# A change to a kernel

A Trainium2 kernel in Tile. Each change is traced through the code before it is run; then its result is given, and at the end why.

## The reference

~~~python
import jax, jax.numpy as jnp
from jax import lax
import numpy as np
D_MODEL = 1024
BATCH = 1
SEQ = 1024
DEPTH = 1
GRID_W = 64
D_MIX = D_MODEL
D_CONV = D_MIX // 2
D_ATTN = D_MIX - D_CONV
HEAD_DIM = 64
N_HEADS = D_ATTN // HEAD_DIM
CONV_WIDTH = 31
NA_ROWS = 8
NA_COLS = 16
D_FF = -(-8 * D_MODEL // (3 * 256)) * 256
D_IN = 2 * D_CONV + 3 * D_ATTN
EPS = 1e-6
kernel_name = "hybrid_conformer_conv_neighbourhood_attn_block"
def rms_norm(x, g):
    xf = x.astype(jnp.float32)
    y = xf * lax.rsqrt(jnp.mean(xf * xf, axis=-1, keepdims=True) + EPS)
    return (y * g.astype(jnp.float32)).astype(x.dtype)
def layer_norm(x, g, b):
    xf = x.astype(jnp.float32)
    mu = jnp.mean(xf, axis=-1, keepdims=True)
    xc = xf - mu
    y = xc * lax.rsqrt(jnp.mean(xc * xc, axis=-1, keepdims=True) + EPS)
    return (y * g.astype(jnp.float32) + b.astype(jnp.float32)).astype(x.dtype)
def conformer_conv(a, gate, dw_kernel, dw_bias, ln_g, ln_b):
    u = a * jax.nn.sigmoid(gate)
    pad = CONV_WIDTH // 2
    y = lax.conv_general_dilated(
        u, dw_kernel[:, None, :], window_strides=(1,), padding=[(pad, pad)],
        dimension_numbers=("NWC", "WIO", "NWC"), feature_group_count=u.shape[-1])
    y = y + dw_bias
    y = layer_norm(y, ln_g, ln_b)
    return jax.nn.silu(y)
def neighbourhood_attention(q, k, v, rpb):
    B, S, H, Dh = q.shape
    rows = S // GRID_W
    kh = min(NA_ROWS, rows)
    kw = NA_COLS
    qg = q.reshape(B, rows, GRID_W, H, Dh)
    kg = k.reshape(B, rows, GRID_W, H, Dh)
    vg = v.reshape(B, rows, GRID_W, H, Dh)
    cols = jnp.arange(GRID_W)
    col_start = jnp.clip(cols - kw // 2, 0, GRID_W - kw)
    col_idx = col_start[:, None] + jnp.arange(kw)[None, :]
    col_bias_idx = col_idx - cols[:, None] + (NA_COLS - 1)
    scale = Dh ** -0.5
    def row_block(r):
        row_start = jnp.clip(r - kh // 2, 0, rows - kh)
        q_r = lax.dynamic_index_in_dim(qg, r, axis=1, keepdims=False)
        k_rows = lax.dynamic_slice_in_dim(kg, row_start, kh, axis=1)
        v_rows = lax.dynamic_slice_in_dim(vg, row_start, kh, axis=1)
        k_win = k_rows[:, :, col_idx]
        v_win = v_rows[:, :, col_idx]
        s = jnp.einsum("bqhd,brqchd->bhqrc", q_r, k_win,
                       preferred_element_type=jnp.float32) * scale
        row_bias_idx = row_start + jnp.arange(kh) - r + (NA_ROWS - 1)
        bias = rpb[:, row_bias_idx][:, :, col_bias_idx]
        s = s + jnp.transpose(bias, (0, 2, 1, 3))[None].astype(jnp.float32)
        p = jax.nn.softmax(s, axis=(-2, -1))
        return jnp.einsum("bhqrc,brqchd->bqhd", p.astype(v_win.dtype), v_win)
    out = lax.map(row_block, jnp.arange(rows))
    return jnp.moveaxis(out, 0, 1).reshape(B, S, H * Dh)
def setup_inputs(seed: int = 0) -> dict:
    key = jax.random.key(seed)
    ks = jax.random.split(key, 16)
    f32 = jnp.float32
    n = lambda k, shape, s: (jax.random.normal(k, shape, f32) * s).astype(f32)
    return {
        "x": n(ks[0], (BATCH, SEQ, D_MODEL), 1.0),
        "norm1_g": 1.0 + n(ks[1], (DEPTH, D_MODEL), 0.02),
        "w_in": n(ks[2], (DEPTH, D_MODEL, D_IN), D_MODEL ** -0.5),
        "q_norm_g": 1.0 + n(ks[3], (DEPTH, HEAD_DIM), 0.02),
        "k_norm_g": 1.0 + n(ks[4], (DEPTH, HEAD_DIM), 0.02),
        "rpb": n(ks[5], (DEPTH, N_HEADS, 2 * NA_ROWS - 1, 2 * NA_COLS - 1), 0.1),
        "dw_kernel": n(ks[6], (DEPTH, CONV_WIDTH, D_CONV), CONV_WIDTH ** -0.5),
        "dw_bias": n(ks[7], (DEPTH, D_CONV), 0.02),
        "conv_ln_g": 1.0 + n(ks[8], (DEPTH, D_CONV), 0.02),
        "conv_ln_b": n(ks[9], (DEPTH, D_CONV), 0.02),
        "w_out": n(ks[10], (DEPTH, D_MIX, D_MODEL), D_MIX ** -0.5),
        "norm2_g": 1.0 + n(ks[11], (DEPTH, D_MODEL), 0.02),
        "w_gate": n(ks[12], (DEPTH, D_MODEL, D_FF), D_MODEL ** -0.5),
        "w_up": n(ks[13], (DEPTH, D_MODEL, D_FF), D_MODEL ** -0.5),
        "w_down": n(ks[14], (DEPTH, D_FF, D_MODEL), D_FF ** -0.5),
    }
def reference(x, norm1_g, w_in, q_norm_g, k_norm_g, rpb, dw_kernel, dw_bias,
              conv_ln_g, conv_ln_b, w_out, norm2_g, w_gate, w_up, w_down):
    B, S, _ = x.shape
    splits = [D_CONV, 2 * D_CONV, 2 * D_CONV + D_ATTN, 2 * D_CONV + 2 * D_ATTN]
    for l in range(DEPTH):
        h = rms_norm(x, norm1_g[l])
        z = h @ w_in[l]
        a, gate, q, k, v = jnp.split(z, splits, axis=-1)
        conv_out = conformer_conv(a, gate, dw_kernel[l], dw_bias[l],
                                  conv_ln_g[l], conv_ln_b[l])
        q = rms_norm(q.reshape(B, S, N_HEADS, HEAD_DIM), q_norm_g[l])
        k = rms_norm(k.reshape(B, S, N_HEADS, HEAD_DIM), k_norm_g[l])
        v = v.reshape(B, S, N_HEADS, HEAD_DIM)
        attn_out = neighbourhood_attention(q, k, v, rpb[l])
        mix = jnp.concatenate([conv_out, attn_out], axis=-1)
        x = x + mix @ w_out[l]
        h = rms_norm(x, norm2_g[l])
        x = x + (jax.nn.silu(h @ w_gate[l]) * (h @ w_up[l])) @ w_down[l]
    return x
_drawn_inputs = setup_inputs
def setup_inputs(seed=0):
    import zlib
    import numpy as np
    out = dict(_drawn_inputs(seed))
    spreads = {}
    factors = {'norm1_g': 5.151,
     'q_norm_g': 8.0,
     'k_norm_g': 8.0,
     'rpb': 5.783,
     'dw_bias': 11.391,
     'conv_ln_g': 19.796,
     'conv_ln_b': 19.197,
     'norm2_g': 4.093}
    for name, (base, spread) in spreads.items():
        noise = np.random.default_rng([zlib.crc32(name.encode()), seed]).standard_normal(out[name].shape)
        drawn = base * np.exp(spread * noise) if base else spread * noise
        out[name] = __import__('jax').numpy.asarray(drawn.astype(out[name].dtype))
    for name, factor in factors.items():
        out[name] = (out[name] * factor).astype(out[name].dtype)
    return out
~~~

## The kernel

This version passes the check below. Parts that the changes do not touch are left out, as marked.

~~~python
import numpy as np
import concourse.bass as bass
import concourse.tile as tile
from concourse import bacc, bass_utils, mybir
F32 = mybir.dt.float32
F32R = mybir.dt.float32r
I32 = mybir.dt.int32
AF = mybir.ActivationFunctionType
OP = mybir.AluOpType
PSUM = bass.MemoryType.PSUM
P = 128
D = 1024
S = 1024
KB = D // P
DC = 512
NH = 8
HD = 64
CW = 31
FF = 2816
FB = FF // P
EPS = 1e-6
NEG = -1e30
GW = 64
AR = 12
SIDE = ((16, 17, 18, 19, 20, 21, 22),) * 2 + ((16, 17, 18, 19, 20, 21, 22, 23, 24),) + (tuple(range(16, 28)),)
WIN = ((0, 24, 8), (8, 32, 0), (24, 32, 0), (40, 24, 0))
def layout(v):
# ... lines 28 to 35 left out
    pairs = [(k, d) for k in range(2) for d in range(2)]
    w4, g4 = [np.stack(w) for w in ([wq[k, d] for k, d in pairs], [gs[:, d, :, k] for k, d in pairs])]
    wd = f["w_down"].reshape(FB, P, D)
    par = np.concatenate([
# ... lines 40 to 47 left out
    out = {
# ... lines 49 to 52 left out
        "w4": w4.reshape(4, P, 2048),
        "g4": g4.reshape(4, P, 2048),
        "gu": gu.reshape(FB, 2, P, KB * P),
        "wd": wd,
# ... lines 57 to 61 left out
def body(tc, a):
    from contextlib import ExitStack
    with ExitStack() as ctx:
        build(ctx, tc, a)
def build(ctx, tc, a):
    nc = tc.nc
    pe, act, dve, pool = nc.tensor, nc.scalar, nc.vector, nc.gpsimd
    sb = ctx.enter_context(tc.tile_pool(name="sb", bufs=1))
    ps = ctx.enter_context(tc.tile_pool(name="ps", bufs=1, space=PSUM))
    ctx.enter_context(tc.manual_schedule())
    dr = ctx.enter_context(tc.tile_pool(name="dr", bufs=1, space=bass.MemoryType.DRAM))
    def T(tag, shape, bufs, name, dt=F32):
        return sb.tile(shape, dt, tag=tag, bufs=bufs, name=name)
    def G(name, dt=F32):
        return T("G", [P, 1024], 22, name, dt)
    def R(name):
        return T("R", [P, 1024], 3, name)
    def H(name, dt=F32):
        return T("H", [P, 4096], 6, name, dt)
    def ST(name, dt=F32):
        return T("st", [P, 512], 5, name, dt)
    def SM(name, n=8):
        return T("sm", [P, 8], 16, name)[:, :n]
    def lr(w):
        return w[:, :512], w[:, 512:]
    def mm(name):
        return ps.tile([P, 512], F32, tag="mm", bufs=4, name=name)
    def tp(name):
        return ps.tile([P, 512], F32, tag="tp", bufs=2, name=name)
    def cv(name):
        return ps.tile([P, 1024], F32, tag="cv", bufs=1, name=name)
    def split(hi, lo, src, sub=(pool,)):
        act.copy(hi, src)
        n = src.shape[-1] // len(sub)
        for i, eng in enumerate(sub):
            sl = slice(i * n, (i + 1) * n)
            eng.tensor_tensor(*[w[..., sl] for w in (lo, src, hi.bitcast(F32))], OP.subtract)
    def mac(acc, l, r, start, stop):
        (lh, ll), (rh, rl) = l, r
        pe.matmul(acc, lh, rh, start=start, stop=False, skip_group_check=True)
        pe.matmul(acc, lh, rl, start=False, stop=False, skip_group_check=True)
        pe.matmul(acc, ll, rh, start=False, stop=stop, skip_group_check=True)
    woven = []
    def weave():
        if woven:
            woven.pop(0)()
    def unravel():
        while woven:
            weave()
    chunks, raws = [], {}
    pos = [0, 0]
    def want(src, name, dst, sub=(pool,)):
        chunks.append((src, name, dst, sub))
    def issue():
        if pos[0] < len(chunks):
            src, name, _, _ = chunks[pos[0]]
            raws[pos[0]] = R(name + "r")
            d = raws[pos[0]]
            if len(src.shape) == 3:
                d = d.rearrange("p (k m) -> p k m", k=src.shape[1])
            nc.sync.dma_start(d, src)
            pos[0] += 1
    def take(n=1, ahead=True):
        for _ in range(n):
            i = pos[1]
            while pos[0] <= i:
                issue()
            _, _, dst, sub = chunks[i]
            hi, lo = dst()
            split(hi, lo, raws.pop(i), sub)
            pos[1] += 1
            if ahead and pos[0] < i + 4:
                issue()
    def take_parts(jobs, n=4, sub=pool, more=True):
        i = pos[1]
        hi, lo = chunks[i][2]()
        w = 1024 // n
        def part(o):
            sl = slice(o, o + w)
            split(hi[:, sl], lo[:, sl], raws[i][:, sl], (sub,))
            if o + w == 1024:
                raws.pop(i)
                if more:
                    issue()
        pos[1] += 1
        jobs.extend(lambda o=o: part(o) for o in range(0, 1024, w))
    def g_pair(name, into):
        def dst():
            hl = (G(name + "h", F32R), G(name + "l", F32R))
            into.append(hl)
            return hl
        return dst
# ... lines 154 to 163 left out
    BLK = {"B11": 0, "B12": 1, "B21": 2, "B22": 3}
    pw = {(w, n): dr.tile([P, 2048], F32, name=f"{w}{n}") for w in ("w4", "g4") for n in ("P1", "P2", "P3", "P4")}
    wq = {}
    def block(w, n):
        return a[w][BLK[n]] if n in BLK else pw[w, n]
    def sum_steps(w, parts):
        h = P // parts
        def put_(n, m, i):
            return lambda: nc.sync.dma_start(pw[w, n][i * h:i * h + h], block(w, m)[i * h:i * h + h])
        def add(n, m, i):
            return lambda: pool.dma_start(pw[w, n][i * h:i * h + h], block(w, m)[i * h:i * h + h], accum_op=OP.add,
                                          max_dma_last_dim=2048)
        both = range(parts)
        head = [put_(n, "B12", i) for n in ("P1", "P3") for i in both]
        head += [add(n, m, i) for n, m in (("P1", "B11"), ("P3", "B22")) for i in both]
        tail = [f(n, m, i) for n, l, r in (("P2", "P1", "B22"), ("P4", "P2", "B21"))
                for f, m in ((put_, l), (add, r)) for i in both]
        head.insert(7, tail.pop(0)) if parts == 2 else None
        return head + tail
    def wq_dst(n, j):
        def dst():
            if j == 0:
                wq[n] = H(f"w{n}", F32R)
            return [wq[n][:, o + j * 1024:o + j * 1024 + 1024] for o in (0, 2048)]
        return dst
# ... lines 189 to 193 left out
    FIRST, SECOND, ALL = slice(0, 256), slice(256, 512), slice(0, 512)
    def load_x(t):
        x_t[t] = G(f"x{t}")
        nc.sync.dma_start(x_t[t], a["x"][t * P:(t + 1) * P, :])
    def load_xt(h, kp, sl):
        if (h, kp) not in xr:
            xr[h, kp] = G(f"xt{h}{kp}").rearrange("p (k s) -> p k s", s=512)
        nc.sync.dma_start(xr[h, kp][:, :, sl], a["xt"][h, kp][:, :, sl])
# ... lines 202 to 222 left out
    t1 = [dr.tile([NH, 16, 15, ncol], F32, name=f"t1{ty}") for ty, ncol in enumerate((24, 32, 24))]
    tf = {(rh, ty): dr.tile([8, 16, NH, AR * t1[ty].shape[-1]], F32, name=f"tf{rh}{ty}")
          for rh in range(2) for ty in range(3)}
    def rstd_of(ss, scale, name):
        n = ss.shape[-1]
        sd = SM(name + "d", n)
        act.activation(sd, ss, AF.Sqrt, bias=eps, scale=scale)
        r = SM(name + "r", n)
        dve.reciprocal(r, sd)
        return r
    r1 = T("r1", [P, 8], 1, "r1")
    def h_split(h, k, sl):
        src = xr[h, k // 2][:, k % 2, sl]
        hi, lo = [w[:, k, sl] for w in hT[h]]
        act.activation(hi, src, AF.Copy, scale=g1[:, k:k + 1])
        dve.scalar_tensor_tensor(lo, src, g1[:, k:k + 1], hi.bitcast(F32), OP.mult, OP.subtract)
    def bn_sum(t, ss=None):
        st, mv = T("bn", [P, 2, 6], 2, f"sb{t}"), SM(f"sv{t}", 2)
        ss = SM(f"s1{t}", 1) if ss is None else ss
        for i in range(2):
            dve.bn_stats(st[:, i], x_t[t][:, i * 512:(i + 1) * 512])
        dve.bn_aggr(mv, st)
        dve.scalar_tensor_tensor(ss, mv[:, 0:1], mv[:, 0:1], mv[:, 1:2], OP.mult, OP.add)
        return ss, 1.0
    def sq_sum(t):
        ss = SM(f"s1{t}", 1)
        act.activation(cv(f"j{t}"), x_t[t], AF.Square, accum_out=ss)
        return ss, 1.0 / D
    def stats1(t):
        ss, scale = (bn_sum if t % 2 else sq_sum)(t)
        sd = SM(f"sd1{t}", 1)
        act.activation(sd, ss, AF.Sqrt, bias=eps, scale=scale)
        dve.reciprocal(r1[:, t:t + 1], sd)
    rb = []
    def r_rows(h):
        if not rb:
            rb.append(G("rb"))
        pt = tp(f"rb{h}")
        for i in range(4):
            pe.transpose(pt[:, i * P:(i + 1) * P], r1[:, 4 * h + i:4 * h + i + 1].to_broadcast([P, P]), ident)
        dve.tensor_copy(rb[0][:, h * 512:(h + 1) * 512], pt)
    def nat(n, t):
        z = mm(f"z{n}{t}")
        h, o = divmod(t * P, 512)
        for k in range(KB):
            mac(z, [q[:, k, o:o + P] for q in hT[h]],
                [q[:, (k % 2) * 512:(k % 2) * 512 + 512] for q in wn[n][k // 2]], k == 0, k == KB - 1)
            weave()
        return z
    u = []
    def span(t):
        lo, hi = max(0, 15 - t), min(S, S + 15 - t)
        return slice(lo, hi), slice(lo + t - 15, hi + t - 15)
    def conv_taps():
        for c in range(4):
            while len(u) <= c or not u[c][1]:
                yield False
            uc = u[c][0]
            acc = cv(f"cv{c}")
            dve.tensor_scalar(acc, uc, dwk[:, c, 15:16], dwb[:, c:c + 1], op0=OP.mult, op1=OP.add)
            yield True
            for t in range(CW):
                if t != 15 and t not in SIDE[c]:
                    o, i = span(t)
                    dve.scalar_tensor_tensor(acc[:, o], uc[:, i], dwk[:, c, t:t + 1], acc[:, o], OP.mult, OP.add)
                    yield True
            for _ in range(2 * len(SIDE[c])):
                if len(aside) <= c or not aside[c][1]:
                    side()
            dve.tensor_tensor(uc, acc, aside[c][0], OP.add)
            yield True
    aside = []
    def side_taps():
        for c in range(4):
            while len(u) <= c or not u[c][1]:
                yield
            uc = u[c][0]
            pa = G(f"pa{c}")
            aside.append([pa, False])
            for n, t in enumerate(SIDE[c]):
                o, i = span(t)
                if n == 0:
                    pool.memset(pa[:, S - 1:], 0.0)
                    act.activation(pa[:, o], uc[:, i], AF.Copy, scale=dwk[:, c, t:t + 1])
                else:
                    pr = G(f"pr{c}{t}")
                    act.activation(pr[:, o], uc[:, i], AF.Copy, scale=dwk[:, c, t:t + 1])
                    pool.tensor_tensor(pa[:, o], pa[:, o], pr[:, o], OP.add)
                aside[c][1] = n == len(SIDE[c]) - 1
                yield
    sides = side_taps()
    def side():
        next(sides, None)
    conv = conv_taps()
    def pump(n):
        for _ in range(n):
            if not next(conv, False):
                return
    qT, kT = H("qT").rearrange("p (c s) -> p c s", s=S), H("kT").rearrange("p (c s) -> p c s", s=S)
    def head_sq(n, t, z):
        sq, ss = ST(f"sq{n}{t}"), SM(f"s{n}{t}")
        r = r1[:, t:t + 1]
        if n == 0 or t < 4:
            act.activation(sq, z, AF.Square, scale=r)
            if n == 0:
                pump(1)
            dve.tensor_reduce(ss, sq.rearrange("p (h d) -> p h d", d=HD), mybir.AxisListType.X, OP.add)
        else:
            for h in range(NH):
                act.activation(sq[:, h * HD:(h + 1) * HD], z[:, h * HD:(h + 1) * HD], AF.Square, scale=r,
                               accum_out=ss[:, h:h + 1])
        sd = SM(f"d{n}{t}")
        act.activation(sd, ss, AF.Sqrt, bias=eps, scale=1.0 / HD)
        return sd
    def head_scale(n, t, z, sd):
        r = SM(f"r{n}{t}")
        dve.reciprocal(r, sd)
        dve.tensor_scalar(r, r, r1[:, t:t + 1], None, op0=OP.mult)
        zn = ST(f"zn{n}{t}")
        dve.tensor_tensor(zn.rearrange("p (h d) -> p h d", d=HD), z.rearrange("p (h d) -> p h d", d=HD),
                          r[:, :, None].to_broadcast([P, NH, HD]), OP.mult)
        return zn
    def head_T(n, t, zn):
        pt = tp(f"zt{n}{t}")
        for c in range(4):
            pe.transpose(pt[:, c * P:(c + 1) * P], zn[:, c * P:(c + 1) * P], ident)
        if n == 0:
            q5 = qT.rearrange("p c (h b i j) -> p c h b i j", h=2, b=4, j=16)
            p5 = pt.rearrange("p (c i b j) -> p c i b j", c=4, i=2, j=16)
            for i in range(2):
                act.activation(q5[:, :, t // 4, :, 2 * (t % 4) + i, :], p5[:, :, i], AF.Copy, scale=qgs)
        else:
            act.activation(kT[:, :, t * P:(t + 1) * P], pt.rearrange("p (c s) -> p c s", s=P), AF.Copy, scale=kg)
    vd = dr.tile([S, 512], F32, name="vd")
    def value_out(t, z):
        vs = ST(f"vs{t}")
        act.activation(vs, z, AF.Copy, scale=r1[:, t:t + 1])
        nc.scalar.dma_start(vd[t * P:(t + 1) * P, :], vs)
    pend = []
    def step(post=None, n_taps=4):
        todo = pend[:]
        pend.clear()
        if post is not None:
            pend.append(post)
        behind()
        for f in todo:
            f(n_taps)
        if not todo:
            pump(n_taps)
        side()
    def head_post(n, t, z):
        def f(n_taps):
            sd = head_sq(n, t, z)
            pump(1 if n == 0 else 2)
            zn = head_scale(n, t, z, sd)
            pump(1)
            woven.extend([lambda: None] * 7)
            woven.append(lambda: head_T(n, t, zn))
            if n == 0:
                side()
        return f
    def glu_step(c, h, part, accs, extra=None):
        acc = accs[part] = mm(f"gl{c}{h}{part}")
        w = [q.rearrange("p (k m) -> p k m", m=P) for q in wag[1 - part, c][0]]
        for k in range(KB):
            mac(acc, [q[:, k, :] for q in w], [q[:, k, :] for q in hT[h]], k == 0, k == KB - 1)
            weave()
        if extra:
            extra(0)
        def gate(n_taps):
            sg = accs["sg"] = ST(f"sg{c}{h}")
            row = rb[0][:, h * 512:(h + 1) * 512]
            dve.tensor_tensor(sg, acc, row, OP.mult)
            act.activation(sg, sg, AF.Sigmoid)
            dve.tensor_tensor(sg, sg, row, OP.mult)
            pump(n_taps - 1)
        def val(n_taps):
            if h == 0:
                u.append([G(f"u{c}"), False])
            dve.tensor_tensor(u[c][0][:, h * 512:(h + 1) * 512], acc, accs["sg"], OP.mult)
            u[c][1] = h == 1
            pump(3)
        step((gate, val)[part])
    aside_dma = []
    def bias_tables():
        neg = G("neg")
        pool.memset(neg, NEG)
        def fill1(ty):
            n = 15 * t1[ty].shape[-1]
            nc.sync.dma_start(t1[ty].rearrange("h j u b -> (h j) (u b)"), neg[:, :n])
        def fill2(rh, ty):
            n = 3 * AR * t1[ty].shape[-1] if ty != 1 else 2 * AR * 32
            for o in range(0, NH * AR * t1[ty].shape[-1], n):
                w = min(n, NH * AR * t1[ty].shape[-1] - o)
                nc.sync.dma_start(tf[rh, ty].rearrange("i j h c -> (i j) (h c)")[:, o:o + w], neg[:, :w])
        def run(ty, j):
            b0, shift = ((max(j - 8, 0), 15), (j, 7), (min(j, 8), 7))[ty]
            o = b0 - j + shift
            nc.sync.dma_start(t1[ty][:, j, :, b0:b0 + 16], a["rpb"][:, :, o:o + 16])
        def rows_of(rh, ty, i):
            ncol = t1[ty].shape[-1]
            a0 = max(i - 4, 0) if rh == 0 else min(i, 4)
            u0 = a0 - i + (7 if rh == 0 else 3)
            nc.sync.dma_start(tf[rh, ty][i, :, :, a0 * ncol:(a0 + 8) * ncol],
                              t1[ty][:, :, u0:u0 + 8, :].rearrange("h j u b -> j h (u b)"))
        for ty in (0, 2, 1):
            fill1(ty)
        for ty in (0, 2, 1):
            aside_dma.extend(lambda ty=ty, j=j: run(ty, j) for j in range(16))
            for rh in range(2):
                aside_dma.append(lambda rh=rh, ty=ty: fill2(rh, ty))
        for ty in (0, 2, 1):
            for rh in range(2):
                aside_dma.extend(lambda rh=rh, ty=ty, i=i: rows_of(rh, ty, i) for i in range(8))
    def behind(n=6):
        for _ in range(n):
            if aside_dma:
                aside_dma.pop(0)()
    def project(n, t, post):
        z = nat(n, t)
        step(post(n, t, z))
    zs = [mm(f"z1{t}") for t in range(2)]
    for kp in range(4):
        parts = []
        take_parts(parts, 2, dve)
        for j in range(2):
            h_split(0, 2 * kp + j, FIRST)
            parts[j]()
        if kp == 0:
            for q in range(4):
                load_xt(0, q, SECOND)
            load_x(0)
            load_x(1)
        if kp == 2:
            load_x(2)
            load_x(3)
        for j in range(2):
            for t in range(2):
                k = 2 * kp + j
                mac(zs[t], [q[:, k, t * P:(t + 1) * P] for q in hT[0]],
                    [q[:, j * 512:(j + 1) * 512] for q in wn[1][kp]], k == 0, k == KB - 1)
    for k in range(KB):
        h_split(0, k, SECOND)
    stats1(0)
    stats1(1)
    pend.extend(head_post(1, t, zs[t]) for t in range(2))
    project(1, 2, head_post)
    stats1(2)
    stats1(3)
    take(1, False)
    for q in range(4):
        load_xt(1, q, ALL)
    project(1, 3, head_post)
    for t in range(4, 8):
        load_x(t)
    take(1)
    r_rows(0)
    for k in range(4):
        h_split(1, k, ALL)
    accs = {}
    glu_step(0, 0, 0, accs)
    for k in range(4, KB):
        h_split(1, k, ALL)
    ss = SM("s14", 4)
    for t in range(4, 8):
        bn_sum(t, ss[:, t - 4:t - 3])
    act.activation(ss, ss, AF.Sqrt, bias=eps)
    dve.reciprocal(r1[:, 4:], ss)
    glu_step(0, 0, 1, accs)
    accs = {}
    glu_step(0, 1, 0, accs)
    glu_step(0, 1, 1, accs, lambda _: r_rows(1))
    for t in range(4, 8):
        project(1, t, head_post)
        if t in (4, 6):
            take()
        if t == 4:
            bias_tables()
    for c in range(1, 4):
        for h in range(2):
            accs = {}
            for part in range(2):
                glu_step(c, h, part, accs)
                if c < 3 and part == 0 or c == 3 and (h, part) != (1, 1):
                    take(2 if c == 3 and h == part == 0 else 1)
    steps = sum_steps("w4", 2)
    late_steps = sum_steps("g4", 1)
    def aside_sum():
        if steps:
            steps.pop(0)()
    def gate_sum(n=1):
        for _ in range(n):
            late_steps.pop(0)()
    for t in range(8):
        project(0, t, head_post)
        if t % 2:
            aside_sum()
        if t % 2 == 0:
            take()
    def table(rh, ty):
        n = AR * t1[ty].shape[-1]
        src = tf[rh, ty].rearrange("i j h c -> (i j) (h c)")
        if rh == 0 and ty == 0:
            parts = [(G(f"tab{k}")[:, :n * min(3, NH - 3 * k)], 3 * k) for k in range(3)]
        else:
            parts = [(H(f"tab{rh}{ty}")[:, :NH * n], 0)]
        heads = []
        for w, h0 in parts:
            nc.sync.dma_start(w, src[:, h0 * n:h0 * n + w.shape[-1]])
            heads += [w[:, o:o + n] for o in range(0, w.shape[-1], n)]
        return heads
    vwt, vw = {}, {}
    def load_vw(cb, g):
        c0, ncol, _ = WIN[cb]
        if g % 2 == 0:
            vwt[cb, g // 2] = G(f"vw{cb}{g}").rearrange("p (g d) -> p g d", d=512)
        vw[cb, g] = vwt[cb, g // 2][:4 * ncol, g % 2, :]
        nc.sync.dma_start(vw[cb, g], vd.rearrange("(r c) d -> r c d", c=GW)[g * 4:g * 4 + 4, c0:c0 + ncol, :])
    k4 = kT.rearrange("p c (r w) -> p c r w", w=GW)
    order = [(rh, cb) for cb in (0, 3, 1, 2) for rh in range(2)]
    tab, es, pTs, os_, at, sums, pp = {}, {}, {}, {}, {}, {}, {}
    def score_mm(i):
        s_, hp = divmod(i, 4)
        rh, cb = order[s_]
        t = rh * 4 + cb
        c0, ncol, _ = WIN[cb]
        out = []
        for hh in range(2):
            s = mm(f"s{i}{hh}")[:, :AR * ncol]
            pe.matmul(s, qT[hh * HD:(hh + 1) * HD, hp, t * P:(t + 1) * P],
                      k4[hh * HD:(hh + 1) * HD, hp, rh * 4:rh * 4 + AR, c0:c0 + ncol], start=True, stop=True)
            out.append(s)
        return out
    def score_exp(i, ss):
        s_, hp = divmod(i, 4)
        rh, cb = order[s_]
        n = AR * WIN[cb][1]
        e = es[i] = G(f"e{i}").rearrange("p (h n) -> p h n", h=2)[:, :, :n]
        rs = SM(f"rs{i}", 2)
        for hh in range(2):
            mx = SM(f"mx{i}{hh}", 1)
            dve.tensor_tensor_reduce(out=e[:, hh], in0=ss[hh], in1=tab[rh, cb][2 * hp + hh], scale=-1.0,
                                     scalar=3.0e38, op0=OP.add, op1=OP.min, accum_out=mx)
            act.activation(e[:, hh], e[:, hh], AF.Exp, bias=mx, scale=-1.0, accum_out=rs[:, hh:hh + 1])
        sums[i] = rs
    def score_norm(i):
        rs = sums.pop(i)
        dve.reciprocal(rs, rs)
        for hh in range(2):
            pool.tensor_scalar(es[i][:, hh], es[i][:, hh], rs[:, hh:hh + 1], 1.0, op0=OP.mult, op1=OP.mult)
    def flip(i):
        s_, hp = divmod(i, 4)
        m = 4 * WIN[order[s_][1]][1]
        pp[i] = cv(f"p{i}")
        for hh in range(2):
            pt = pp[i][:, hh * 512:hh * 512 + 384]
            for g in range(3):
                pe.transpose(pt[:m, g * P:(g + 1) * P], es[i][:, hh, g * m:(g + 1) * m], ident)
        pTs[i] = G(f"pT{i}").rearrange("p (n h q) -> p n h q", h=2, q=P)[:m, :3]
    def flip_out(i, hh):
        m = pTs[i].shape[0]
        (dve.tensor_copy, act.copy)[hh](pTs[i][:, :, hh], pp[i][:m, hh * 512:hh * 512 + 384].rearrange(
            "p (n q) -> p n q", q=P))
    def weigh(i):
        s_, hp = divmod(i, 4)
        rh, cb = order[s_]
        if hp == 0:
            os_[s_] = tp(f"o{s_}").rearrange("p (c q) -> p c q", c=4)
        for g in range(3):
            for hh in range(2):
                c = (2 * hp + hh) * HD
                pe.matmul(os_[s_][hh * HD:(hh + 1) * HD, hp], vw[cb, rh + g][:, c:c + HD], pTs[i][:, g, hh],
                          start=g == 0, stop=g == 2)
    rowf, diff, a11 = [], [], {}
    def evac_hi(s_):
        rh, cb = order[s_]
        if rh == 0:
            if not rowf:
                rowf.extend(G(f"rf{j}").rearrange("p (c b q) -> p c b q", c=2, b=4) for j in range(2))
            for j in range(2):
                act.copy(rowf[j][:, :, cb], os_[s_][:, 2 * j:2 * j + 2])
        else:
            a11[cb] = [w.rearrange("p (c q) -> p c q", c=4) for w in lr(G(f"a11{cb}", F32R))]
            act.copy(a11[cb][0], os_[s_])
    def evac_lo(s_, js=(0, 1)):
        rh, cb = order[s_]
        if rh == 0:
            return
        if not diff:
            diff.extend(G(f"df{j}").rearrange("p (c b q) -> p c b q", c=2, b=4) for j in range(2))
        for j in js:
            cs = slice(2 * j, 2 * j + 2)
            hi, lo = [w[:, cs] for w in a11[cb]]
            dve.tensor_tensor(lo, os_[s_][:, cs], hi.bitcast(F32), OP.subtract)
            dve.tensor_tensor(diff[j][:, :, cb], os_[s_][:, cs], rowf[j][:, :, cb], OP.subtract)
    def value(t):
        if t % 2 == 0 or t > 4:
            aside_sum()
        z = nat(2, t)
        step(lambda n_taps: (value_out(t, z), pump(n_taps)))
    jobs = []
    def load_window(cb):
        for g in range(4):
            load_vw(cb, g)
# ... lines 627 to 650 left out
    xd = dr.tile([S, D], F32, name="xd")
    x2, xn, qop = {}, {}, {}
    def lhs(p, c, cb):
        if p == "n1":
            return [w[:, c] for w in a11[cb]]
        q, o = qop[LHS[p]], c * 512 + cb * P
        return [q[:, o:o + P], q[:, 2048 + o:2048 + o + P]]
    LHS = {"n7": "Q3", "n4": "A22", "n6": "Q2", "n5": "Q1", "n2": "A12", "n3": "Q4"}
    RHS = {"n1": "B11", "n7": "P3", "n4": "P4", "n6": "P2", "n5": "P1", "n2": "B21", "n3": "B22"}
    CB = (0, 3, 1, 2)
    def proj(p, cb, acc, cs=range(4), start=True):
        w = wq[RHS[p]]
        for c in cs:
            mac(acc, lhs(p, c, cb), [w[:, o + c * 512:o + c * 512 + 512] for o in (0, 2048)],
                start and c == 0, c == 3)
            weave()
    def q_split(n, f, j, eng):
        if j == 0:
            qop[n] = H(n, F32R)
        split(*[qop[n][:, o + j * 1024:o + j * 1024 + 1024] for o in (0, 2048)],
              f[j].rearrange("p c b q -> p (c b q)"), (eng,))
    wide = [None] * 3
    def four(name):
        n = len(wide)
        wide.append(lr(cv(name)) if n % 4 == 0 else wide[n - 2] if n % 4 == 2 else None)
        return tp(name) if n % 2 else wide[n][n % 4 // 2]
    def conv_T(t):
        y = mm(f"y{t}")
        for c in range(4):
            pe.transpose(y[:, c * P:(c + 1) * P], u[c][0][:, t * P:(t + 1) * P], ident)
        return y
    mvs = par[:, 8:24].rearrange("p (t n) -> p t n", n=2)
    rc = par[:, 24:32]
    def conv_norm(t):
        y = conv_T(t)
        st6 = SM(f"bs{t}", 6)
        dve.bn_stats(st6, y)
        dve.bn_aggr(mvs[:, t], st6)
        if t % 2 == 0:
            xh.extend(lr(G(f"xh{t}")))
        act.copy(xh[t], y)
    def rsqrt(out, v, name):
        n = v.shape[-1]
        w, g, q = SM(name + "w", n), SM(name + "g", n), SM(name + "q", n)
        dve.tensor_scalar(w, v, EPS, None, op0=OP.add)
        dve.tensor_scalar(g.bitcast(I32), w.bitcast(I32), 1, None, op0=OP.logical_shift_right)
        dve.tensor_scalar(g.bitcast(I32), g.bitcast(I32), -1.0, float(0x5F3759DF), op0=OP.mult, op1=OP.add)
        yield
        for i in range(3):
            if i == 2:
                yield
            dve.tensor_tensor(q, g, g, OP.mult)
            dve.scalar_tensor_tensor(q, q, 0.25 ** i, w, OP.mult, OP.mult)
            dve.scalar_tensor_tensor(g, q, -3.0, g, OP.add, OP.mult)
        dve.tensor_scalar(out, g, -0.125, None, op0=OP.mult)
        yield
    def conv_scale(t, eng):
        eng.tensor_scalar(xh[t], xh[t], mvs[:, t, 0:1], rc[:, t:t + 1], op0=OP.subtract, op1=OP.mult)
    def conv_silu(h, c):
        y = four(f"z{h}{c}")
        for i in range(4):
            pe.transpose(y[:, i * P:(i + 1) * P], xh[4 * h + i][:, c * P:(c + 1) * P], ident)
        act.activation(y, y, AF.Silu, bias=lnb[:, c:c + 1], scale=lng[:, c:c + 1])
        n = ("A22", "A12")[h]
        if c == 0:
            qop[n] = H(n, F32R)
        tiles = lambda w: w.rearrange("p (b i j) -> p i b j", b=4, j=16)
        hi, lo = [tiles(qop[n][:, o + c * 512:o + c * 512 + 512]) for o in (0, 2048)]
        y4 = y.rearrange("p (i b j) -> p i b j", b=4, j=16)
        split(hi, lo, y4, (dve,))
        if h == c == 0:
            tails.append(lambda: conv_diff(h, c, y4))
        else:
            conv_diff(h, c, y4)
    tails = []
    def conv_diff(h, c, y4):
        tiles = lambda w: w.rearrange("p (b i j) -> p i b j", b=4, j=16)
        d, r = [tiles(w[c // 2][:, c % 2].rearrange("p b q -> p (b q)")) for w in (diff, rowf)]
        dve.tensor_tensor(d, y4, d, OP.subtract if h else OP.add)
        if h == 0:
            dve.tensor_tensor(r, r, y4, OP.subtract)
    def rows(ap, t):
        rh, cb = divmod(t, 4)
        return ap.rearrange("(h i w) d -> h i w d", h=2, w=GW)[rh, :, cb * 16:cb * 16 + 16, :]
    def load_x2(t):
        x2[t] = G(f"x2{t}")
        nc.sync.dma_start(x2[t], rows(a["x"], t))
    def put(t, d, acc, op=OP.add, eng=dve):
        w = x2[t][:, d * 512:(d + 1) * 512]
        eng.tensor_tensor(w, w, acc, op)
    xh, pb = [], {}
    def fill(*cs):
        if 0 not in pb:
            pb[0] = mm("n10")
        proj("n1", 0, pb[0], cs)
    def read(p, cb):
        acc = pb[cb]
        if p == "n1":
            put(4 + cb, 0, acc)
            put(4 + cb, 1, acc, OP.subtract)
        elif p == "n7":
            put(cb, 1, acc, OP.subtract)
            put(cb, 0, acc)
        elif p in ("n4", "n6"):
            put(cb, 0, acc, OP.add if p == "n4" else OP.subtract)
        elif p == "n5":
            put(cb, 1, acc)
            put(4 + cb, 1, acc)
            norm2(cb)
        elif p == "n2":
            put(4 + cb, 0, acc)
        else:
            put(4 + cb, 1, acc)
            norm2(4 + cb)
    for i in range(2, 32 + 2):
        if i == 5:
            tab[0, 1] = tab[0, 2] = table(0, 1)
        if i == 9:
            tab[1, 1] = tab[1, 2] = table(1, 1)
        if i in (6, 12):
            load_window(i // 6)
        if i in (13, 17, 21, 25):
            take_parts(jobs, more=i < 21)
        if i in (2, 4, 9, 11, 16, 18):
            aside_sum()
        if i in (3, 6, 13, 21, 28):
            gate_sum()
        if i in (32, 33):
            issue()
        if i < 32:
            ss = score_mm(i)
        if i >= 32:
            fill(*((0, 1) if i == 32 else (2,)))
        if i < 33:
            score_norm(i - 1)
        flip(i - 2)
        flip_out(i - 2, 1)
        if i < 32:
            score_exp(i, ss)
        flip_out(i - 2, 0)
        if i % 3 == 0 and i < 27:
            conv_norm(i // 3 - 1)
        if i == 25:
            root = rsqrt(rc, mvs[:, :, 1], "rc")
        if 25 <= i < 28:
            next(root)
        if 28 <= i < 32:
            conv_scale(2 * i - 56, dve)
            conv_scale(2 * i - 55, dve)
        if i == 33:
            act.activation(warm, eps, AF.Silu)
            conv_silu(0, 0)
        if i > 2:
            weigh(i - 3)
            if i % 4 == 2:
                evac_hi(i // 4 - 1)
            elif i > 6 and i % 4 in (0, 3):
                evac_lo((i + 1) // 4 - 2, (0,) if i % 4 == 3 else (1,))
        if jobs:
            jobs.pop(0)()
    fill(3)
    sd2 = {}
    def norm2(t):
        nc.sync.dma_start(xd[t * P:(t + 1) * P, :], x2[t])
        ss = SM(f"s2{t}", 1)
        act.activation(cv(f"jk{t}"), x2[t], AF.Square, accum_out=ss)
        sd2[t] = SM(f"r2{t}d", 1)
        act.activation(sd2[t], ss, AF.Sqrt, bias=eps, scale=1.0 / D)
    def norm2_out(t):
        r = SM(f"r2{t}r", 1)
        dve.reciprocal(r, sd2[t])
        xn[t] = G(f"xn{t}")
        dve.scalar_tensor_tensor(xn[t], x2[t], r, g2b, OP.mult, OP.mult)
    HK, QF = KB // 2, FB // 2
    raws2, top, tsum = {}, {}, {}
    ms = [m + h * QF for m in range(QF) for h in range(2)]
    SRC = {"m6": "P2", "m5": "P1", "m7": "P3", "m3": "B22", "m4": "P4"}
    firsts = [(i, None) for i in range(4)] + [(p, pr) for pr in range(2) for p in SRC]
    queue = firsts + [(i, j) for i in range(4, FB) for j in range(2)]
    def next_raw():
        if queue:
            n, j = key = queue.pop(0)
            raws2[key] = R(f"gu{n}{j}")
            if n in SRC:
                src = block("g4", SRC[n])[64 * j:64 * j + 64].rearrange("(i r) (h e) -> (r h) i e", i=2, h=4)
                nc.sync.dma_start(raws2[key].rearrange("p (i e) -> p i e", i=2), src)
            else:
                nc.sync.dma_start(raws2[key], a["gu"][ms[n], j or 0])
    def t_sums(i, ns):
        (b11, b21), (b12, b22) = lr(raws2[i, 0]), lr(raws2[i, 1])
        for n in ns:
            if n in (1, 3):
                tsum[i, n // 2] = G(f"ts{i}{n}")
            p1, p2 = lr(tsum[i, 0])
            o, l, r = ((p1, b11, b12), (p2, p1, b22), (None, b12, b22), (None, p2, b21))[n - 1]
            dve.tensor_tensor(lr(tsum[i, 1])[n - 3] if o is None else o, l, r, OP.add)
    ORDER = ("m1", "m6", "m2", "m5", "m7", "m3", "m4")
    products = [(i, p) for k in (0, 2) for p in ("m1", "m2") for i in (k, k + 1)]
    products += [(i, p) for k in (0, 2) for p in SRC for i in (k, k + 1)]
    products += [(i, p) for i in range(4, FB) for p in ORDER]
    tasks = list(products)
    def prep(n=1):
        for _ in range(n):
            if not tasks:
                return
            i, p = tasks.pop(0)
            top[i, p] = lr(G(f"t{i}{p}", F32R))
            if i < 4:
                key = (i, None) if p in ("m1", "m2") else (p, i // 2)
                src = lr(raws2[key])[p == "m2" if p in ("m1", "m2") else i % 2]
                last = p == "m2" or p in SRC and i % 2
            else:
                if p in ("m1", "m6"):
                    t_sums(i, (1, 2) if p == "m1" else (3, 4))
                b = {"m1": (0, 0), "m2": (0, 1), "m3": (1, 1)}.get(p)
                n = {"m5": 0, "m6": 1, "m7": 2, "m4": 3}.get(p)
                src = lr(raws2[i, b[0]])[b[1]] if b else lr(tsum[i, n // 2])[n % 2]
# ... lines 868 to 870 left out
                next_raw()
    h2 = []
    sn, sop, xT = {}, {}, {}
    def s_sum(t, ns, eng):
        (x11, x12), (x21, x22) = lr(xT[t]), lr(xT[t + 4])
        for n in ns:
            if n == 1:
                sn[t] = G(f"sn{t}")
            s1, s2 = lr(sn[t])
            if n == 4:
                if not s4:
                    s4.extend(G(f"s4{j}").rearrange("p (k s) -> p k s", s=512) for j in range(2))
                for j in range(2):
                    eng.tensor_tensor(s4[j][:, :, t * P:(t + 1) * P], *[w[:, j * 256:(j + 1) * 256].rearrange(
                        "p (k s) -> p k s", s=P) for w in (x12, s2)], OP.subtract)
                continue
            o, l, r = ((s1, x21, x22), (s2, x11, s1), (x21, x11, x21))[n - 1]
            eng.tensor_tensor(o, l, r, OP.subtract)
    s4 = []
    def s_rows(n, t):
        return {"S1": lambda: sn[t][:, :512], "S2": lambda: sn[t][:, 512:], "S3": lambda: xT[t + 4][:, :512],
                "A22": lambda: xT[t + 4][:, 512:]}[n]()
    def s_split(n, t, eng=dve):
        if n == "S4":
            if t == 0:
                q = [lr(G(f"S4{i}", F32R)) for i in range(HK)]
                sop[n] = [[w[h] for w in q] for h in range(2)]
            split(sop[n][0][t], sop[n][1][t], s4[t // 2][:, t % 2], (eng,))
            return
        if n not in sop:
            q = H(n, F32R).rearrange("p (w k s) -> p w k s", w=2, s=512)
            sop[n] = [[q[:, h, i] for i in range(HK)] for h in range(2)]
            sop[n, "all"] = [q[:, h] for h in range(2)]
        split(*[w[:, :, t * P:(t + 1) * P] for w in sop[n, "all"]],
              s_rows(n, t).rearrange("p (k s) -> p k s", s=P), (eng,))
    rest = []
    def turn(t, j):
        if not h2:
            h2.extend(H(f"h2{w}", F32R).rearrange("p (k s) -> p k s", s=512) for w in range(2))
        pt = (tp, mm)[j](f"t2{t}{j}")
        for i in range(4):
            kb = 4 * j + i
            pe.transpose(pt[:, i * P:(i + 1) * P], xn[t][:, kb * P:(kb + 1) * P], ident)
        if j == 0:
            xT[t] = G(f"xT{t}")
        w = lr(xT[t])[j]
        if t < 4:
            hi, lo = [q[:, 4 * j:4 * j + 4, t * P:(t + 1) * P] for q in h2]
            p3 = pt.rearrange("p (k s) -> p k s", s=P)
            act.copy(hi, p3)
            act.copy(w, pt)
            rest.append(lambda: dve.tensor_tensor(lo, p3, hi.bitcast(F32), OP.subtract))
        else:
            act.copy(w, pt)
    g2b = G("g2b")
    nc.sync.dma_start(g2b, a["g2"].to_broadcast([P, D]))
    skip = lambda: None
    cs = {}
    def weaves(n, **at):
        row = [[] for _ in range(n)]
        for k, fs in at.items():
            row[int(k[1:])].extend(fs if isinstance(fs, (list, tuple)) else [fs])
        woven.extend(lambda fs=fs: [f() for f in fs] for fs in row)
    def QS(n, f, j, eng):
        return lambda: q_split(n, f, j, eng)
    def C(h, c):
        return lambda: conv_silu(h, c)
    def N(t):
        return lambda: norm2_out(t)
    def U(t, j):
        return lambda: turn(t, j)
    def SS(t, *ns, eng=dve):
        return lambda: s_sum(t, ns, eng)
    def SP(n, t, eng=dve):
        return lambda: s_split(n, t, eng)
    lo2 = lambda: rest.pop(0)()
    def group(p, cbs=CB):
        for cb in cbs:
            more = p in ("n7", "n5")
            if not more:
                pb[cb] = mm(f"{p}{cb}")
            proj(p, cb, pb[cb], start=not more)
            read(p, cb)
    for cb in CB:
        load_x2(4 + cb)
    weaves(12, s0=lambda: (weigh(31), evac_hi(7), evac_lo(7)), s1=QS("Q3", diff, 0, pool), s2=lambda: tails.pop()(), s3=lambda: read("n1", 0),
           s4=QS("Q3", diff, 1, pool), s6=C(0, 1), s10=take)
    group("n1", CB[1:])
    for cb in CB:
        load_x2(cb)
    gate_sum()
    weaves(16, s1=C(0, 2), s5=take, s9=C(0, 3), s13=QS("Q2", diff, 0, pool))
    group("n7")
    weaves(16, s0=C(1, 0), s2=QS("Q2", diff, 1, pool), s4=take, s6=C(1, 1), s9=take, s12=QS("Q1", rowf, 0, pool))
    group("n4")
    gate_sum()
    weaves(16, s0=C(1, 2), s2=take, s5=C(1, 3), s7=QS("Q1", rowf, 1, pool), s10=take, s13=QS("Q4", diff, 0, pool))
    group("n6")
    weaves(16, s1=take, s3=QS("Q4", diff, 1, pool), s6=take, s9=N(0), s13=N(3))
    group("n5")
    gate_sum()
    while pos[0] < len(chunks):
        issue()
    for _ in range(3):
        next_raw()
    weaves(16, s0=take, s1=[N(1), U(0, 0)], s2=U(0, 1), s3=[lo2, lo2], s4=U(3, 0), s5=[U(3, 1), N(2)], s6=[lo2, lo2],
           s7=U(1, 0), s8=U(1, 1), s9=[lo2, lo2, prep], s10=[U(2, 0), take], s11=U(2, 1), s12=[lo2, lo2], s13=prep)
    group("n2")
    weaves(16, s3=prep, s7=prep, s9=N(4), s12=U(4, 0), s13=[U(4, 1), N(7)], s15=SS(0, 1, 2))
    group("n3")
    sop["A11"], sop["A12"] = ([[w[:, o + k] for k in range(HK)] for w in h2] for o in (0, HK))
    plan = {
        0: dict(s0=U(7, 0), s1=[U(7, 1), N(5)], s2=SP("S2", 0), s3=SS(3, 1, 2)),
        1: dict(s0=U(5, 0), s1=[U(5, 1), N(6)], s2=SP("S2", 3), s3=SS(1, 1, 2)),
        2: dict(s0=U(6, 0), s1=[U(6, 1), lambda: act.activation(warm, eps, AF.Silu)], s2=SP("S2", 1), s3=SS(2, 1, 2)),
        3: dict(s0=SP("S2", 2), s2=SP("S1", 0), s3=SP("S1", 3)),
        4: dict(s0=SP("S1", 1), s1=SP("S1", 2), s2=SS(0, 3), s3=SS(3, 3)),
        5: dict(s0=SS(1, 3), s1=SS(2, 3), s2=SS(0, 4, eng=pool), s3=SS(3, 4, eng=pool)),
        6: dict(s0=SS(1, 4, eng=pool), s1=SS(2, 4, eng=pool), s3=SP("S3", 0)),
        7: dict(s1=SP("S3", 3), s3=SP("S3", 1)),
        8: dict(s1=SP("S3", 2)),
        9: dict(s1=SP("S4", 0), s3=SP("S4", 1)),
        10: dict(s1=SP("S4", 2)),
        11: dict(s1=SP("S4", 3)),
        12: dict(s1=SP("A22", 0), s3=SP("A22", 1)),
        13: dict(s1=SP("A22", 2), s3=SP("A22", 3)),
    }
    sd = dr.tile([QF, P, 7 * 512], F32, name="sd")
    LEFT = {"m1": "A11", "m2": "A12", "m3": "S4", "m4": "A22", "m5": "S1", "m6": "S2", "m7": "S3"}
    gt, bank, sl, u2, late = {}, {}, {}, {}, []
    def product(i, p):
        w = {"m1": "A", "m2": "A", "m7": "D", "m4": "D"}.get(p, "B")
        if p in ("m1", "m6", "m7"):
            bank[i, w] = (tp if w == "D" else mm)(f"{w}{i}")
        acc, (th, tl), s = bank[i, w], top.pop((i, p)), sop[LEFT[p]]
        for k in range(HK):
            mac(acc, [q[:, k * P:(k + 1) * P] for q in (th, tl)], [s[h][k] for h in range(2)],
                k == 0 and p in ("m1", "m6", "m7"), k == HK - 1)
            weave()
        return acc
    def evac(i, p, acc):
        if p == "m1":
            gt[i] = G(f"g{i}")
        l, r = lr(gt[i])
        if p == "m1":
            act.copy(l, acc)
        elif p == "m6":
            u2[i] = ST(f"u2{i}")
            dve.tensor_tensor(u2[i], acc, l, OP.subtract)
        elif p == "m2":
            if i < 4 and i % 2 == 0:
                sl[i], sl[i + 1] = lr(G(f"sl{i}"))
            elif i > 3:
                sl[i] = acc
            act.activation(sl[i], acc, AF.Silu)
        elif p == "m5":
            dve.tensor_tensor(r, acc, l, OP.subtract)
        elif p == "m7":
            dve.tensor_tensor(r, r, acc, OP.subtract)
        elif p == "m3":
            dve.tensor_tensor(l, acc, l, OP.subtract)
            dve.tensor_tensor(l, sl[i], l, OP.mult)
            keep(i, 0, l)
        else:
            dve.tensor_tensor(acc, acc, u2[i], OP.subtract)
            act.activation(acc, acc, AF.Silu)
            def f():
                dve.tensor_tensor(r, acc, r, OP.mult)
                keep(i, 1, r)
            late.append(f)
    kept = {}
    def keep(i, j, w):
        k, h = divmod(i, 2)
        kept[h, j] = w
        if (j, h) != (1, 0):
            c = {(0, 0): 4, (0, 1): 5, (1, 1): 6}[j, h]
            nc.sync.dma_start(sd[k][:, c * 512:(c + 1) * 512], w)
        seen.add((i, j))
        if all((2 * k + hh, jj) in seen for hh in range(2) for jj in range(2)):
            g11, g21, g12, g22 = kept[0, 0], kept[0, 1], kept[1, 0], kept[1, 1]
            q = [G(f"sd{k}{n}") for n in range(2)]
            (s1, s2), (s3, s4) = lr(q[0]), lr(q[1])
            def f(n):
                o, x, y, op = ((s1, g21, g22, OP.add), (s2, s1, g11, OP.subtract),
                               (s3, g11, g21, OP.subtract), (s4, g12, s2, OP.subtract))[n]
                dve.tensor_tensor(o, x, y, op)
                if n in (1, 3):
                    nc.sync.dma_start(sd[k][:, n // 2 * 1024:n // 2 * 1024 + 1024], q[n // 2])
            extra.extend(lambda n=n: f(n) for n in range(4))
    seen, extra = set(), []
    SEQ = ("m1", "m2", "m6", "m5", "m7", "m3", "m4")
    COL = {"m1": 4, "m2": 5, "m6": 1, "m5": 0, "m7": 2, "m3": 3, "m4": 6}
    items = [(p, k) for p in SEQ for k in range(QF)]
    wd, sraw, blk, t2, ops, om = {}, {}, {}, {}, {}, {}
    def load_wd(k, h):
        if k not in wd:
            wd[k] = G(f"wd{k}")
        nc.sync.dma_start(wd[k][:, h * 512:(h + 1) * 512], a["wd"][k, :, h * 512:(h + 1) * 512])
# ... lines 1069 to 1083 left out
    def t2_at(k):
        if 0 not in t2:
            t2[0] = H("t2")
        return (t2[0] if k < 8 else om["m1"])[:, k % 8 * 512:k % 8 * 512 + 512]
# ... lines 1088 to 1111 left out
    def prep_items(n):
        for _ in range(n):
            prep_item(n_prep[0])
            n_prep[0] += 1
    for n, (i, p) in enumerate(products):
# ... lines 1117 to 1120 left out
        if late and p != "m4":
            late.pop(0)()
        if extra and p in ("m2", "m5", "m7", "m6"):
            extra.pop(0)()
        prep()
        if i == FB - 1 and p in ("m2",):
# ... lines 1127 to 1130 left out
    while late:
        late.pop(0)()
    while extra:
        extra.pop(0)()
    GA = [mm(f"A{t}d") for t in range(4)]
    GB = [tp("B0d"), tp("B1d"), *lr(cv("B2d"))]
    res = {}
    def load_res(p, t):
        tok, d = {"m2": (0, 0), "m3": (0, 1), "m4": (1, 0), "m7": (1, 1)}[p]
        res[p, t] = ST(f"res{p}{t}")
        nc.sync.dma_start(res[p, t], xd[(4 * tok + t) * P:(4 * tok + t + 1) * P, d * 512:(d + 1) * 512])
    def store(p, t, w):
        tok, d = {"m2": (0, 0), "m3": (0, 1), "m4": (1, 0), "m7": (1, 1)}[p]
        (nc.scalar if p == "m4" else nc.sync).dma_start(
            rows(a["out"], 4 * tok + t)[:, :, d * 512:(d + 1) * 512], w)
    def quarter(w, o, t):
        return w[:, o + t * 512:o + t * 512 + 512]
# ... lines 1148 to 1166 left out
    def add_res(p, t):
        w = {"m7": quarter(om["u"], 2048, t), "m3": quarter(om["m1"], 2048, t), "m4": quarter(om["u"], 0, t)}[p]
        pool.tensor_tensor(w, w, res[p, t], OP.add)
    def down(n, t):
        p, k = items[n]
        acc, q = (GA if p in ("m1", "m2", "m7", "m4") else GB)[t], ops[n]
        mac(acc, [q[:, h, t * P:(t + 1) * P] for h in range(2)], [q[:, 2 + h] for h in range(2)],
            k == 0 and p in ("m1", "m6", "m7"), k == QF - 1)
# ... lines 1175 to 1197 left out
def kernel(**inputs):
    arrays = layout(inputs)
    nc = bacc.Bacc("TRN2", target_bir_lowering=False, num_devices=1)
    aps, ins = {}, {}
    for k, v in arrays.items():
        ins[f"in_{k}"] = v
        aps[k] = nc.dram_tensor(f"in_{k}", v.shape, mybir.dt.from_np(v.dtype), kind="ExternalInput").ap()
    aps["out"] = nc.dram_tensor("out_0_dram", (S, D), F32, kind="ExternalOutput").ap()
    with tile.TileContext(nc) as tc:
        body(tc, aps)
    r = bass_utils.run_bass_kernel_spmd(nc, [ins], core_ids=[0])
    return r.results[0]["out_0_dram"][None]
~~~

## The check

Each version is built for the chip and then run in the instruction-level simulator with its race detector on. The run must end, and the outputs must be finite and agree with the reference within bounds. A version can fail by a data race, a semaphore race, a deadlock, NaN or inf, wrong values, a read of memory that it has not written, or a refusal by the build. The simulator fills memory that was never written with NaN and refuses most reads of bytes that still belong to an earlier tile. Tile gives a tile its slot at its first write; tiles of one tag take their slots in the order in which the code first writes them, while other ready work may be reordered; a deadlock over slots is found when the kernel is built.

## Change 1, to the kernel above

~~~diff
--- before.py
+++ after.py
@@ -958,17 +958,14 @@
     group("n1", CB[1:])
     for cb in CB:
         load_x2(cb)
-    gate_sum()
     weaves(16, s1=C(0, 2), s5=take, s9=C(0, 3), s13=QS("Q2", diff, 0, pool))
     group("n7")
     weaves(16, s0=C(1, 0), s2=QS("Q2", diff, 1, pool), s4=take, s6=C(1, 1), s9=take, s12=QS("Q1", rowf, 0, pool))
     group("n4")
-    gate_sum()
     weaves(16, s0=C(1, 2), s2=take, s5=C(1, 3), s7=QS("Q1", rowf, 1, pool), s10=take, s13=QS("Q4", diff, 0, pool))
     group("n6")
     weaves(16, s1=take, s3=QS("Q4", diff, 1, pool), s6=take, s9=N(0), s13=N(3))
     group("n5")
-    gate_sum()
     while pos[0] < len(chunks):
         issue()
     for _ in range(3):
~~~

### Trace

1. The diff has three hunks' worth of removal in one place, all the same line.
   - First `gate_sum()`, after `load_x2(cb)` and before the `n7` weave: touches `late_steps`, so the DRAM tiles `g4P1` to `g4P4`.
   - Second `gate_sum()`, after `group("n4")`: same list.
   - Third `gate_sum()`, after `group("n5")` and before the `issue()` drain and three `next_raw()` calls: same list.
   No SBUF tag, PSUM bank or shape is altered directly.

2. What each call does: `late_steps.pop(0)()`, with n=1. The list is `late_steps = sum_steps("g4", 1)`. With parts=1, h=128 and `both` is range(1). `head` is put P1 from B12, put P3 from B12, add B11 into P1, add B22 into P3: four entries. `tail` is put P2 from P1, add B22 into P2, put P4 from P2, add B21 into P4: four entries. The `head.insert(7, ...)` runs only for parts == 2. The total is 8 entries.

3. How many calls remain? In the loop `for i in range(2, 32 + 2)`, the line `if i in (3, 6, 13, 21, 28): gate_sum()` gives five. Before the change the three removed calls made eight, which matches the list exactly. Since `gate_sum` pops without a guard, a ninth call would have raised an error on an empty list, so the left-out lines cannot have held a spare call in the passing kernel. After the change five entries run.

4. By index: i=3 runs put P1, i=6 put P3, i=13 add P1, i=21 add P3, i=28 put P2 from P1. The entries never issued are add(P2, B22), put(P4, P2) and add(P4, B21). So `pw["g4","P2"]` holds B12+B11 instead of B12+B11+B22, and `pw["g4","P4"]` receives no write at all.

5. Does anything else write P4 of g4? `pw` is written only by `put_` and `add` inside `sum_steps`, and the other instance, `steps`, is built with `"w4"`, keyed to separate DRAM tiles. `aside_sum` pops only that list. No other printed writer exists.

6. Is P4 read? `SRC` has `"m4": "P4"`, and `firsts` holds `(p, pr)` for pr in 0, 1 and each p. `queue` therefore has four `(i, None)`, then m6, m5, m7, m3, m4 for pr=0, so `("m4", 0)` is at index 8, and `("m4", 1)` at 13. `next_raw` computes `block("g4", "P4")`; P4 is not in `BLK`, so it returns `pw["g4", "P4"]`, and rows 64*j to 64*j+63 are loaded into an `R` tile by `nc.sync.dma_start`.

7. Could that load be skipped? `products` contains `(0, "m4")`, and `prep` for i<4 reads `raws2[("m4", 0)]`, so the entry must exist; the first three `next_raw()` calls take entries 0 to 2, and later ones follow in `prep`. The condition before that call is left out, yet the key has to be loaded for `prep` to work. The read of the unwritten tile happens on every schedule.

8. P2 read for m6, at index 4: `block("g4", "P2")` was written by the put at i=28, so this load has data, but it lacks B22. That alone would give finite wrong gate values in `m6`, and only show at the output comparison.

9. Do the removals free or starve anything else? The dropped DMAs were one sync copy and two pool accumulates, and no later code pops `late_steps`. The `R` slots and the `take`/`issue` sequence do not involve them. No wait cycle arises from work that is simply absent; the P4 loads have no producer to wait for.

10. Weighing: two faults follow from the lost steps. P2 short of B22 is finite and visible only at the end. P4 is a DRAM tile with no write and is still read, so this read has no valid contents, and the simulator fills unwritten memory with NaN. The unwritten read is met before any output comparison and is certain. The NaN downstream would be its consequence. The forecast is a failure by a read of memory never written, with NaN as the nearest alternative.

Verdict before the run: it reads memory that it has not written, or goes out of bounds (chance of passing: 2 in 100).

### Result

The version produced NaN or inf.

~~~text
NonfiniteError: g4P4_72 has 131072 nan elements, 100%
~~~

## Trying a fix

Steps 4 to 7 already found it. `g4P4_72` is `pw["g4", "P4"]`, and 131072 = 64 × 2048 is one half load in `next_raw`. The repair must issue the last three `late_steps`, also completing P2, before that load; `gate_sum` in the loop does so outside the weaves.

~~~diff
--- before.py
+++ after.py
@@ -774,5 +774,5 @@
         if i in (2, 4, 9, 11, 16, 18):
             aside_sum()
-        if i in (3, 6, 13, 21, 28):
+        if i in (3, 6, 13, 21, 28, 29, 31, 33):
             gate_sum()
         if i in (32, 33):
~~~

Eight indices now pop all eight entries: the add into P2 at 29, the put of P4 at 31 and its add at 33, each after its source in program order. Every load by `next_raw` comes later. No tile or slot is added. The new risk is closer spacing: the Pool and sync queues wait on each other's transfers, but only on earlier ones, so no cycle forms. A race from the moved transfers remains a small risk. Chance of passing: 91 in 100.

The patched version passed the check.

The run confirms that popping all eight entries inside the loop passes the check; it does not show the three indices singly, nor was the patched version run on a chip. The patch cures the fault and leaves the deleted calls out of the `weaves` section. It gives up spacing: four pops fall in passes 28 to 33. By the code, free passes before 28 would serve too, since `pop(0)` keeps the list order; that was not run.

## Why change 1 failed

The rule comes from the code: `late_steps` is a list of deferred transfers, and a tile in it is complete only when each of its entries has been popped before the tile is read. Before the change, five pops in the loop and three between the groups emptied the list ahead of the first `next_raw`. A chip would be harmed too: by the code, P2 lacks B22 and P4 holds whatever its DRAM bytes held.

The trace in hindsight. The cause was right: steps 3 to 7 decided it, by counting five pops for eight entries and following P4 to its reader. The trace expected an unwritten-read report, and the run reported NaN. Step 10 ranked these the wrong way round: NaN was the reported failure, and it was named in g4P4 itself. The second fault, P2 without B22 (steps 4 and 8), was not reached by the message and was never run alone; the patched version completes P2 as well. Step 7 rested on left-out lines for the loading inside `prep`, which it inferred from the key.

To carry over. When calls that pop a list of deferred DMA steps are removed, count the pops left against the list's length and look for readers of the tiles written by the entries that are never popped.
